# A change to a kernel

A Trainium2 kernel in Tile. Each change is traced through the code before it is run; then its result is given, and at the end why.

## The inputs

From the reference program:

~~~python
D_MODEL = 2048
BATCH = 1
SEQ = 512
DEPTH = 1
RNN_WIDTH = D_MODEL
RNN_BLOCKS = 16
CONV_WIDTH = 4
RG_C = 8.0
N_HEADS = 16
HEAD_DIM = D_MODEL // N_HEADS
KV_RANK = 512
IDX_HEADS = 16
IDX_DIM = 64
TOPK_MAX = 256
Q_BLOCK = 128
PEER_HEADS = 8
PEER_KEYS = 128
PEER_EXPERTS = PEER_KEYS * PEER_KEYS
PEER_QDIM = 256
PEER_TOPK = 16
PEER_CHUNK = 128
EPS = 1e-6
SPLITS = (RNN_WIDTH, N_HEADS * HEAD_DIM, KV_RANK, IDX_HEADS * IDX_DIM, IDX_DIM, IDX_HEADS, D_MODEL, D_MODEL)
IN_WIDTH = sum(SPLITS)
kernel_name = "hybrid_rglru_dsa_peer"
_drawn_inputs = setup_inputs
def setup_inputs(seed: int = 0) -> dict:
    key = jax.random.key(seed)
    ks = jax.random.split(key, 24)
    f32 = jnp.float32
    nrm = lambda k, shape, scale: jax.random.normal(k, shape, f32) * scale
    gain = lambda k, shape: 1.0 + 0.05 * jax.random.normal(k, shape, f32)
    bw = RNN_WIDTH // RNN_BLOCKS
    a_c = jax.random.uniform(ks[9], (DEPTH, RNN_WIDTH), f32, 0.9, 0.999)
    a = a_c ** (1.0 / RG_C)
    rg_lambda = jnp.log(a) - jnp.log1p(-a)
    return {
        "x": nrm(ks[0], (BATCH, SEQ, D_MODEL), 1.0),
        "norm_mix_g": gain(ks[1], (DEPTH, D_MODEL)),
        "w_in": nrm(ks[2], (DEPTH, D_MODEL, IN_WIDTH), D_MODEL ** -0.5),
        "conv_w": nrm(ks[3], (DEPTH, CONV_WIDTH, RNN_WIDTH), CONV_WIDTH ** -0.5),
        "conv_b": nrm(ks[4], (DEPTH, RNN_WIDTH), 0.02),
        "rg_wa": nrm(ks[5], (DEPTH, RNN_BLOCKS, bw, bw), bw ** -0.5),
        "rg_ba": nrm(ks[6], (DEPTH, RNN_WIDTH), 0.1),
        "rg_wx": nrm(ks[7], (DEPTH, RNN_BLOCKS, bw, bw), bw ** -0.5),
        "rg_bx": nrm(ks[8], (DEPTH, RNN_WIDTH), 0.1),
        "rg_lambda": rg_lambda,
        "kv_norm_g": gain(ks[10], (DEPTH, KV_RANK)),
        "w_uk": nrm(ks[11], (DEPTH, N_HEADS, KV_RANK, HEAD_DIM), KV_RANK ** -0.5),
        "w_uv": nrm(ks[12], (DEPTH, N_HEADS, KV_RANK, HEAD_DIM), KV_RANK ** -0.5),
        "idx_ln_g": gain(ks[13], (DEPTH, IDX_DIM)),
        "idx_ln_b": nrm(ks[14], (DEPTH, IDX_DIM), 0.02),
        "w_o": nrm(ks[15], (DEPTH, D_MODEL, D_MODEL), D_MODEL ** -0.5),
        "norm_ffn_g": gain(ks[16], (DEPTH, D_MODEL)),
        "peer_wq": nrm(ks[17], (DEPTH, D_MODEL, PEER_HEADS * PEER_QDIM), D_MODEL ** -0.5),
        "peer_keys1": nrm(ks[18], (DEPTH, PEER_KEYS, PEER_QDIM // 2), (PEER_QDIM // 2) ** -0.5),
        "peer_keys2": nrm(ks[19], (DEPTH, PEER_KEYS, PEER_QDIM // 2), (PEER_QDIM // 2) ** -0.5),
        "peer_u": nrm(ks[20], (DEPTH, PEER_EXPERTS, D_MODEL), D_MODEL ** -0.5),
        "peer_v": nrm(ks[21], (DEPTH, PEER_EXPERTS, D_MODEL), PEER_HEADS ** -0.5),
        "norm_final_g": gain(ks[22], (D_MODEL,)),
    }
def setup_inputs(seed=0):
    import zlib
    import numpy as np
    out = dict(_drawn_inputs(seed))
    spreads = {}
    factors = {'rg_ba': 3.35, 'kv_norm_g': 3.354, 'idx_ln_g': 2.763, 'idx_ln_b': 4.143, 'rg_bx': 4.19}
    for name, (base, spread) in spreads.items():
        noise = np.random.default_rng([zlib.crc32(name.encode()), seed]).standard_normal(out[name].shape)
        drawn = base * np.exp(spread * noise) if base else spread * noise
        out[name] = __import__('jax').numpy.asarray(drawn.astype(out[name].dtype))
    for name, factor in factors.items():
        out[name] = (out[name] * factor).astype(out[name].dtype)
    return out
~~~

## The kernel

This version passes the check below. Parts that the changes do not touch are left out, as marked.

~~~python
from collections import deque
from contextlib import ExitStack
import concourse.bass as bass
import concourse.tile as tile
from concourse import mybir
from concourse.masks import make_identity
F32 = mybir.dt.float32
F32R = mybir.dt.float32r
U32 = mybir.dt.uint32
BF16 = mybir.dt.bfloat16
AF = mybir.ActivationFunctionType
OP = mybir.AluOpType
AX = mybir.AxisListType
S = 512
# ... lines 15 to 23 stand in the diff
E_CONST = 2.718281828459045
BLOCKS = ((0, 0, 1, 16), (16, 1, 3, 8), (40, 4, 4, 4), (56, 8, 8, 1))
def bcast_row(ap, n):
    return bass.AP(tensor=ap.tensor, offset=ap.offset, ap=[[0, 128], [1, n]])
class Pieces:
    def __init__(self, nc, raws, parts, plan, split, load_ahead, split_ahead):
        self.nc, self.raws, self.parts, self.plan, self.split = nc, raws, parts, plan, split
        self.la, self.sa = load_ahead, split_ahead
        self.raw, self.out = {}, {}
        self.loaded = self.done = self.cur = 0
        self.after = {}
        self.extra = None
    def load_to(self, n):
# ... lines 37 to 43 stand in the diff
            for f in self.after.pop(self.loaded, ()):
                f()
            self.loaded += 1
    def split_to(self, n):
        while self.done < min(n, len(self.plan)):
            self.load_to(self.done + 1)
            r, w = self.raw.pop(self.done)
            hi = self.parts.tile([128, 1024], F32R, name="whi")
            lo = self.parts.tile([128, 1024], F32R, name="wlo")
            self.split(hi[:, :w], lo[:, :w], r[:, :w], self.plan[self.done][2])
            self.out[self.done] = (hi, lo)
            self.done += 1
    def next(self, key, ahead=None):
        assert self.plan[self.cur][0] == key, (self.plan[self.cur][0], key)
        i = self.cur
        self.cur += 1
        self.load_to(i + 1)
        self.split_to(i + 1 + (self.sa if ahead is None else ahead))
        self.load_to(i + 1 + self.la)
        return self.out.pop(i)
def program(tc, a, out):
# ... lines 65 to 67 left out
    def pool(stack, name, bufs=1, **kw):
        return stack.enter_context(tc.tile_pool(name=name, bufs=bufs, reuse_waits="tile", **kw))
# ... lines 70 to 72 left out
    big2 = pool(wide, "big2", side="right")
    raws = pool(root, "raws", 3)
# ... lines 75 to 84 left out
        (lo_eng or nc.vector).tensor_tensor(out=lo, in0=src, in1=hi.bitcast(F32), op=OP.subtract)
    plan = []
    V, G = nc.vector, nc.gpsimd
    for kp in range(KT):
        plan.append((("nat", kp), a["wnat"][:, kp], V))
    def plan_col(name, c, eng=V):
        for hf in range(2):
            plan.append(((name, c, hf), a[name][c, hf], eng))
    for c in range(40):
        plan_col("wt", c)
    for hd in range(16):
        plan_col("wt", 40 + 2 * hd)
        if hd % 2 == 0:
            for j in range(2):
                plan.append((("wukv", hd // 2, j), a["wukv"][hd // 2, j], V))
        plan_col("wt", 41 + 2 * hd)
    for n in range(4):
        for kp in range(8):
# ... lines 103 to 112 stand in the diff
        i0 = max(i for k, i in order if k == "u") + 1
        order += [("u", i) for i in range(i0, min(i0 + n, 128))]
    for kind, i in order:
        if kind == "u":
            for hf in range(2):
                plan.append((("u", i, hf), a["ut"][i, hf], G if i < GT0 else V))
        else:
            for pc in range(KT):
                plan.append((("v", i, pc), a["vt"][i, pc], V))
    W = Pieces(nc, raws, parts, plan, split, 5, 2)
    bg = deque()
    def step(n):
        if callable(n):
            n()
            return
        for _ in range(min(n, len(bg))):
            bg.popleft()()
    def flush():
# ... lines 131 to 135 left out
    def col_tile(name, c, xh, xl, p=None, fill=1, t0=0, mid=None):
        p = acc() if p is None else p
        for hf in range(2):
            whi, wlo = W.next((name, c, hf))
            for j in range(8):
                k = hf * 8 + j
                cs = slice(j * 128, (j + 1) * 128)
# ... lines 143 to 147 left out
    ident = consts.tile([128, 128], F32, name="ident")
    half = consts.tile([128, 1], F32, name="half")
    def rstd(v_out, ss, n, scale):
        nc.vector.tensor_scalar(v_out, ss, scale, EPS, op0=OP.mult, op1=OP.add)
        nc.gpsimd.tensor_tensor(out=v_out, in0=v_out, in1=half.to_broadcast([128, n]), op=OP.pow)
    def to_T(nat, th, tl, t, psum=tmp):
        for q in range(KT // 4):
            p = psum()
            for j in range(4):
                k = q * 4 + j
                nc.tensor.transpose(p[:, j * 128:(j + 1) * 128], nat[:, k * 128:(k + 1) * 128], ident)
            sl = (slice(None), slice(q * 4, q * 4 + 4), slice(t * 128, (t + 1) * 128))
            split(th[sl], tl[sl], p.rearrange("p (k t) -> p k t", k=4))
    xg = big.tile([128, KT, S], F32, name="xg", tag="M")
    xn = big2.tile([128, NT, D], F32, name="xn", tag="Tl")
    fst = ExitStack()
    fp = pool(fst, "fp")
    st = ExitStack()
    ixp = pool(st, "ixp")
    nat = pool(st, "nat")
    st0 = ExitStack()
    np_ = pool(st0, "norm", 3)
    H = {}
    rs = nat.tile([128, NT], F32, name="rs")
    gT = nat.tile([128, KT], F32, name="gmT")
    dr0 = pool(st, "dr0", space=bass.MemoryType.DRAM)
# ... lines 174 to 180 left out
    W.after = {0: [load_xt(1, 2)], 1: [load_xt(2, 4)], 2: [load_xt(4, 6), load_xn(0)], 3: [load_xn(1)],
               4: [load_xt(6, 8)], 5: [load_xn(2)], 6: [load_xt(8, 10)], 7: [load_xn(3)], 8: [load_xt(10, 12)],
               10: [load_xt(12, 14)], 11: [load_xt(14, 16)]}
    W.load_to(1)
    make_identity(nc, ident)
    nc.vector.memset(half, -0.5)
# ... lines 187 to 191 left out
    X = {}
# ... lines 193 to 195 left out
    def x_piece(k):
# ... lines 197 to 199 left out
        X[k] = xh, xl
    def x_stat(t):
        nc.scalar.activation(xn[:, t], xn[:, t], AF.Square, accum_out=rs[:, t:t + 1])
    def x_rstd():
        rsB = X["rs"] = nat.tile([128, S], F32, name="rsB", tag="zr")
        rstd(rs, rs, NT, 1.0 / D)
        nc.sync.dma_start(rsd.rearrange("(t p) -> p t", p=128), rs)
        nc.sync.dma_start(rsB, bass.AP(tensor=rsd.tensor, offset=rsd.offset, ap=[[0, 128], [1, S]]))
    def h_scale(k):
        if 0 <= k < KT:
            nc.vector.tensor_tensor(out=xg[:, k], in0=xg[:, k], in1=X["rs"], op=OP.mult)
# ... lines 211 to 226 left out
    W.split_to(1)
    x_gain(1)
    x_piece(1)
    W.split_to(2)
# ... lines 231 to 237 left out
    def load_consts():
        nc.sync.dma_start(kvg, bcast_row(a["kvg"], 512))
        nc.sync.dma_start(ig, bcast_row(a["idxg"], 64))
        nc.sync.dma_start(ib, bcast_row(a["idxb"], 64))
        nc.sync.dma_start(chan, a["chan"])
    W.after[13] = [load_consts]
    CW, CB, BA, BX, LAM = 0, 4, 5, 6, 7
# ... lines 245 to 248 left out
    def softplus0():
# ... lines 250 to 253 left out
        nc.gpsimd.tensor_tensor(out=lt[:, 1], in0=ebase.to_broadcast([128, 16]), in1=lt[:, 0], op=OP.pow)
    def softplus1():
        nc.vector.tensor_scalar(lt[:, 2], lt[:, 1], 2.0, None, op0=OP.add)
# ... lines 257 to 260 left out
        for k in range(8, -1, -1):
            nc.gpsimd.tensor_mul(lt[:, 4], lt[:, 4], lt[:, 3])
            nc.gpsimd.tensor_scalar(lt[:, 4], lt[:, 4], 1.0 / (2 * k + 1), None, op0=OP.add)
        nc.gpsimd.tensor_mul(lt[:, 4], lt[:, 4], lt[:, 2])
    def softplus2():
        nc.vector.tensor_scalar(lt[:, 5], chan[:, LAM], -1.0, 0.0, op0=OP.mult, op1=OP.max)
        nc.vector.scalar_tensor_tensor(sp[:, 0], lt[:, 4], 2.0, lt[:, 5], op0=OP.mult, op1=OP.add)
# ... lines 268 to 275 left out
    def nat_mm(kp, t, w):
        sl = slice(t * 128, (t + 1) * 128)
        for j in range(2):
            c = slice(j * 296, (j + 1) * 296)
            mm3(pk[t][j][:, :296], X[kp][0][:, sl], X[kp][1][:, sl], w[0][:, c], w[1][:, c], kp == 0, kp == KT - 1)
    HP0 = 9
    for kp in range(KT - 1):
        w = W.next(("nat", kp))
# ... lines 284 to 300 left out
    w14, w15 = w, W.next(("nat", KT - 1))
    for t in range(NT):
        nat_mm(KT - 2, t, w14)
        nat_mm(KT - 1, t, w15)
        nc.scalar.activation(nts[:, t, :296], pk[t][0][:, :296], AF.Copy, scale=rs[:, t:t + 1])
# ... lines 306 to 315 left out
    def kv_sq():
        nc.vector.tensor_scalar(wi, nts[:, :, 576:592], 2.0 ** -5, None, op0=OP.mult)
        nc.vector.tensor_reduce(out=ns[:, 1], in_=KI, axis=AX.X, op=OP.add)
        sq = nat.tile([128, 512], F32, name="sq")
        for t in range(NT):
            nc.scalar.activation(sq, CN[:, t], AF.Square, accum_out=ns[:, 0, t:t + 1])
        nc.vector.tensor_scalar(ns[:, 1], ns[:, 1], -1.0 / 64, None, op0=OP.mult)
        nc.vector.tensor_tensor(out=KI, in0=KI, in1=ns[:, 1, :, None].to_broadcast(B64), op=OP.add)
        nc.vector.tensor_tensor(out=k2[:, :, 1], in0=KI, in1=KI, op=OP.mult)
        nc.vector.tensor_reduce(out=ns[:, 2], in_=k2[:, :, 1], axis=AX.X, op=OP.add)
        rstd(ns[:, 2], ns[:, 2], NT, 1.0 / 64)
        rstd(ns[:, 0], ns[:, 0], NT, 1.0 / 512)
    def kv_ln():
        nc.vector.tensor_tensor(out=KI, in0=KI, in1=ns[:, 2, :, None].to_broadcast(B64), op=OP.mult)
        nc.vector.tensor_tensor(out=KI, in0=KI, in1=ig[:, None, :].to_broadcast(B64), op=OP.mult)
        for j in range(2):
            nc.vector.tensor_tensor(out=k2[:, :, j], in0=KI, in1=ib[:, None, :].to_broadcast(B64), op=OP.add)
# ... lines 333 to 335 left out
    def kv_T(t):
        sl = slice(t * 128, (t + 1) * 128)
        p = tmp()
        for j in range(4):
            nc.tensor.transpose(p[:, j * 128:(j + 1) * 128], CN[:, t, j * 128:(j + 1) * 128], ident)
        split(cTh[:, :, sl], cTl[:, :, sl], p.rearrange("p (k t) -> p k t", k=4))
        p2 = tmp()
        nc.tensor.transpose(p2[:, :128], k2[:, t].rearrange("p a d -> p (a d)"), ident)
        nc.scalar.copy(kH[:, sl], p2[:, :128])
        for e, r in enumerate((slice(0, 64), slice(64, 128))):
            nc.vector.tensor_tensor(out=kL[e][r, sl], in0=p2[r, :128], in1=kH[r, sl].bitcast(F32), op=OP.subtract)
    def scores(c, q):
        for i in range(1, NT):
            sl = slice((i - 1) * 128, i * 128)
            n = (i + 1) * 128
            for e in range(2):
# ... lines 352 to 355 left out
                r = ixp.tile([128, S], F32, name="r", bufs=2)
# ... lines 357 to 359 left out
                else:
                    nc.vector.scalar_tensor_tensor(mask[i], r[:, :n], wi[:, i, hd:hd + 1], mask[i],
                                                   op0=OP.mult, op1=OP.add)
    bg.extend([lambda: None, kv_sq, lambda: (kv_ln(), kv_rms()), lambda: (kv_T(0), kv_T(1)),
               lambda: (kv_T(2), kv_T(3))])
    wait = deque()
    for c in range(8):
        p = col_tile("wt", c, hTh, hTl, fill=1, t0=128)
        q = [ixp.tile([128, S - 128], F32R, name=f"qi{e}", bufs=3) for e in range(2)]
        ql = ixp.tile([128, S - 128], F32R, name="qil", bufs=2)
        h0, h1 = slice(0, 64), slice(64, 128)
# ... lines 371 to 376 left out
        if len(wait) > 1 or c > 2:
            scores(*wait.popleft())
        wait.append((c, q))
# ... lines 380 to 396 left out
    sel = deque([select] + [top8] * 16 + [selected])
    RP = {}
    def rt(name, w=S, dt=F32, bufs=1):
        return RP["p"].tile([128, w], dt, name=name, bufs=bufs)
    def rnn_in(n, pxr):
# ... lines 402 to 407 left out
        xc = rt("xc", bufs=2)
        nc.scalar.activation(xc, xb[:, 1:1 + S], AF.Identity, bias=chan[:, CB, n:n + 1],
                             scale=chan[:, CW, n:n + 1])
        for i in range(1, 4):
            nc.vector.scalar_tensor_tensor(xc, xb[:, 1 + i:1 + i + S], chan[:, CW + i, n:n + 1], xc,
                                           op0=OP.mult, op1=OP.add)
# ... lines 414 to 418 left out
    def rnn_gates(n, xc, xch, xcl, gwh, gwl, pgr):
# ... lines 420 to 424 left out
        def s1():
            nc.scalar.activation(thr, pr, AF.Tanh, bias=hb[:, 0, n:n + 1], scale=0.5)
            nc.scalar.activation(thi, pi, AF.Tanh, bias=hb[:, 1, n:n + 1], scale=0.5)
            nc.scalar.activation(thg, pgr, AF.Tanh, scale=0.5)
        def s2():
            nc.scalar.activation(e, thr, AF.Exp, bias=sp[:, 2, n:n + 1], scale=sp[:, 2, n:n + 1])
            nc.scalar.activation(T, thr, AF.Tanh, bias=sp[:, 1, n:n + 1], scale=sp[:, 1, n:n + 1])
            nc.vector.scalar_tensor_tensor(u, thi, 1.0, xc, op0=OP.add, op1=OP.mult)
            nc.vector.tensor_scalar(e, e, 0.5, 0.5, op0=OP.mult, op1=OP.add)
        def s3():
            nc.vector.scalar_tensor_tensor(av, T, 1.0, e, op0=OP.add, op1=OP.mult)
            nc.vector.scalar_tensor_tensor(av, av, 2.0, e, op0=OP.subtract, op1=OP.mult)
            nc.scalar.activation(T, T, AF.Sqrt)
        def s4():
            nc.vector.scalar_tensor_tensor(T, T, -1.0, av, op0=OP.mult, op1=OP.mult)
            nc.vector.tensor_scalar(av, av, -2.0, -1.0, op0=OP.mult, op1=OP.add)
            nc.vector.tensor_mul(u, u, T)
            nc.vector.tensor_tensor_scan(out=h, data0=av, data1=u, initial=0.0, op0=OP.mult, op1=OP.add)
            nc.vector.scalar_tensor_tensor(mixed[:, n], thg, 1.0, h, op0=OP.add, op1=OP.mult)
        bg.extend([s1, s2, s3, s4])
    pend = None
    for n in range(16):
        pxr = col_tile("wt", 8 + 2 * n, hTh, hTl, fill=1)
        if n == 0:
            while wait:
                scores(*wait.popleft())
            st.close()
# ... lines 452 to 459 left out
        for _ in range(2):
            if sel:
                bg.append(sel.popleft())
# ... lines 463 to 465 left out
    def qk_softmax(hd, qh, ql, kh, kl):
# ... lines 467 to 469 left out
        for i in range(NT):
            n = (i + 1) * 128
            m = max(n, 256)
            sl = slice(i * 128, (i + 1) * 128)
            pl = acc() if e and i < 2 else tmp()
            mm3(pl[:, :m], qh[:, sl], ql[:, sl], kh[:, e, :m], kl[:, e, :m], True, True)
            P = ap_.tile([128, n], F32, name=f"P{i}")
            sm = ap_.tile([128, 3], F32, name="sm", bufs=4)
            nc.vector.tensor_tensor_reduce(out=P, in0=pl[:, :n], in1=mask[i], scale=-(128 ** -0.5),
                                           scalar=3e38, op0=OP.add, op1=OP.min, accum_out=sm[:, 0:1])
            nc.scalar.activation(P, P, AF.Exp, bias=sm[:, 0:1], scale=-1.0, accum_out=sm[:, 1:2])
            Ps.append(P)
            SM.append(sm)
# ... lines 483 to 487 left out
    def p_T(Ps):
        PTh, PTl = AP_["PT"]
        for i in range(NT):
            n = (i + 1) * 128
            pt = tmp()
            for k in range(i + 1):
                nc.tensor.transpose(pt[:, k * 128:(k + 1) * 128], Ps[i][:, k * 128:(k + 1) * 128], ident)
# ... lines 495 to 497 left out
            split(dst(PTh), dst(PTl), pt[:, :n].rearrange("p (k q) -> p k q", q=128))
    def o_T(hd, vh, vl, thg):
# ... lines 500 to 502 left out
        for k in range(4):
            q0 = min(k * 128, 256)
            cs = slice(k * 384 + q0, k * 384 + S)
            vs = slice(e * 128, (e + 1) * 128)
            mm3(po[:, q0:], vh[:, k, vs], vl[:, k, vs], PTh[:, cs], PTl[:, cs], k == 0, k == 3)
        nc.vector.scalar_tensor_tensor(thg, thg, 1.0, po, op0=OP.add, op1=OP.mult)
        nc.gpsimd.tensor_tensor(out=mixed[:, hd], in0=mixed[:, hd], in1=thg, op=OP.add)
    last = None
    for hd in range(16):
        p = col_tile("wt", 40 + 2 * hd, hTh, hTl, fill=3)
        if hd == 0:
            while sel:
                bg.append(sel.popleft())
            flush()
            st2.close()
            st = ExitStack()
            ap_ = AP_["p"] = pool(st, "ap")
# ... lines 520 to 529 left out
        if hd % 2 == 0:
            ukh, ukl = W.next(("wukv", hd // 2, 0))
            kh = ap_.tile([128, 2, S], F32R, name="kh")
            kl = ap_.tile([128, 2, S], F32R, name="kl")
            for e in range(2):
                p = acc()
                for c in range(4):
                    cs = slice(c * 256 + e * 128, c * 256 + e * 128 + 128)
# ... lines 538 to 542 left out
            uvh, uvl = W.next(("wukv", hd // 2, 1))
            vh = ap_.tile([128, 4, 256], F32R, name="vh")
            vl = ap_.tile([128, 4, 256], F32R, name="vl")
            for t2 in range(2):
                p = acc()
                for t in range(2):
                    sl = slice((t2 * 2 + t) * 128, (t2 * 2 + t + 1) * 128)
                    for c in range(4):
                        cs = slice(c * 256, c * 256 + 256)
# ... lines 552 to 557 left out
        pg = col_tile("wt", 41 + 2 * hd, hTh, hTl, fill=3)
        thg = ap_.tile([128, S], F32, name="athg", bufs=2)
        nc.scalar.activation(thg, pg, AF.Tanh, scale=0.5)
        last = ((hd, vh, vl), Ps, thg)
    p_T(last[1])
    mTh = big2.tile([128, KT, S], F32R, name="mTh", tag="Th")
    mTl = big2.tile([128, KT, S], F32R, name="mTl", tag="Tl")
    for k in range(2):
        split(mTh[:, k], mTl[:, k], mixed[:, k])
    o_T(*last[0], last[2])
    for k in range(2, KT):
        split(mTh[:, k], mTl[:, k], mixed[:, k])
    st.close()
    fst.close()
    pe = ExitStack()
    dp = pool(pe, "dp")
    h2g = dp.tile([128, D], F32, name="h2g")
    ss = dp.tile([128, NT, 4], F32, name="ss2")
# ... lines 576 to 586 stand in the diff
    gf = xp.tile([128, D], F32, name="gf", bufs=1)
    nc.gpsimd.dma_start(gf, bcast_row(a["gffn"], D))
    rs4 = dp.tile([128, NT], F32, name="rs4")
    def h2_rstd(t):
        rs = rs4[:, t:t + 1]
        nc.gpsimd.tensor_scalar(rs, ss[:, t, 3:], 1.0 / D, rs, op0=OP.mult, op1=OP.add)
        nc.gpsimd.tensor_tensor(out=rs, in0=rs, in1=half, op=OP.pow)
    for t in range(NT):
        H[t] = h2g if t == 0 else xp.tile([128, D], F32, name="h2n", bufs=3)
    def h2_nat(t):
        a1, a2, a3 = slice(0, 1024), slice(1024, 1536), slice(1536, 2048)
        nc.scalar.activation(H[t][:, a1], H[t][:, a1], AF.Copy, scale=rs4[:, t:t + 1])
        nc.vector.tensor_scalar(H[t][:, a2], H[t][:, a2], rs4[:, t:t + 1], None, op0=OP.mult)
# ... lines 600 to 607 stand in the diff
        XS = []
        for t in range(NT):
            xs = xp.tile([128, 512], F32, name="xs")
            nc.sync.dma_start(xs, a["x"][t * 128:(t + 1) * 128, ns])
            XS.append(xs)
        def wo_mm(t, kp, whi, wlo):
            sl = slice(t * 128, (t + 1) * 128)
            for j in range(2):
                k = kp * 2 + j
                c = slice(j * 512, (j + 1) * 512)
                mm3(pa[t], mTh[:, k, sl], mTl[:, k, sl], whi[:, c], wlo[:, c], k == 0, k == KT - 1)
        def x1_out(t):
            X1[t] = x1A[:, ns] if t == 0 else xp.tile([128, 512], F32, name="x1t")
            nc.vector.scalar_tensor_tensor(X1[t], pa[t], 0.5, XS[t], op0=OP.mult, op1=OP.add)
            nc.scalar.activation(XS[t], X1[t], AF.Square, accum_out=ss[:, t, n:n + 1])
            if t:
                nc.gpsimd.dma_start(x1d[(t - 1) * 128:t * 128, ns], X1[t])
        late_ = 2 if n == 3 else 0
        for kp in range(8 - late_):
            w = W.next(("wo", n, kp))
            for t in range(NT):
                wo_mm(t, kp, *w)
        if late_:
            h2h, h2l = mTh, mTl
            ws = [W.next(("wo", n, 8 - late_ + j), 2 - j) for j in range(late_)]
            for t in range(NT):
# ... lines 634 to 637 left out
                if t >= 2:
                    to_T(H.pop(t - 2), h2h, h2l, t - 2, acc)
                h2_nat(t)
        else:
            for t in range(NT):
                x1_out(t)
            for t in range(NT):
                nc.vector.tensor_tensor(out=H[t][:, ns], in0=X1[t], in1=gf[:, ns], op=OP.mult)
        if n == 2:
            nc.vector.tensor_reduce(out=rs4, in_=ss[:, :, :3], axis=AX.X, op=OP.add)
            nc.vector.tensor_scalar(rs4, rs4, 1.0 / D, EPS, op0=OP.mult, op1=OP.add)
    p0 = acc()
    w0 = [W.next(("wq", 0, hf), 1 - hf) for hf in range(2)]
    def wq0(t0):
        for k in range(KT):
            cs = slice(k % 8 * 128, k % 8 * 128 + 128)
            mm3(p0[:, t0:t0 + 256], w0[k // 8][0][:, cs], w0[k // 8][1][:, cs], h2h[:, k, t0:t0 + 256],
                h2l[:, k, t0:t0 + 256], k == 0, k == KT - 1)
    to_T(H.pop(2), h2h, h2l, 2)
    wq0(0)
    to_T(H.pop(3), h2h, h2l, 3)
    W.split_to(W.cur + 1)
    wq0(256)
    xsp.close()
    NLO = 8192 // ND - KT
    hc = pool(pe, "hc")
    h2m = big.tile([128, 8192], F32R, name="h2m", tag="M")
    h2r = hc.tile([128, KT - NLO, ND], F32R, name="h2r")
    h2v = h2m[:, :(KT + NLO) * ND].rearrange("p (k t) -> p k t", t=ND)
    def dense(k):
# ... lines 668 to 675 stand in the diff
    rowno = kx.tile([128, 16, 16], BF16, name="rowno")
    nc.gpsimd.iota(rowno, pattern=[[1, 16], [0, 16]], base=0, channel_multiplier=0,
                   allow_small_or_imprecise_dtypes=True)
    iota = kx.tile([128, 128], F32, name="iota")
    nc.gpsimd.iota(iota, pattern=[[1, 128]], base=0, channel_multiplier=0, allow_small_or_imprecise_dtypes=True)
    idx = kx.tile([128, 2, NT, 8, 16], F32, name="idx")
    ga = kx.tile([128, NT, 8, 16], F32, name="ga")
    tk = pool(tks, "tk")
    bgb = deque()
    def wq_fill():
        for _ in range(4):
            if bg:
                bg.popleft()()
            if bgb:
                bgb.popleft()()
    B4 = [128, NT, 16, 16]
    def key_scores(c, qT):
        pss = tmp()
        for t in range(NT):
            nc.tensor.matmul(pss[:, t * 128:(t + 1) * 128], qT[:, t * 128:(t + 1) * 128], kT[:, c % 2],
                             start=True, stop=True)
        sc = tk.tile([128, NT, 128], F32, name="sc", bufs=2)
        nc.scalar.copy(sc, pss.rearrange("p (t k) -> p t k", t=NT))
        hd, hf = divmod(c, 2)
        if hf == 0:
            key_scores.v = tk.tile([128, 2, NT, 16], F32, name="v12", bufs=2)
            key_scores.i = tk.tile([128, 2, NT, 16], U32, name="i12", bufs=2)
        v12, i12 = key_scores.v, key_scores.i
        for r in range(2):
            s8 = slice(r * 8, r * 8 + 8)
# ... lines 706 to 716 left out
        if hf == 1:
            bg.append(lambda: merge(hd, v12, i12))
    def merge(hd, v12, i12):
        i12f = tk.tile([128, 2, NT, 16], BF16, name="i12f", bufs=2)
        cand = tk.tile([128, NT, 64], F32, name="cand", bufs=2)
        tv = tk.tile([128, NT, 16], F32, name="tv", bufs=2)
        tp = tk.tile([128, NT, 16], U32, name="tp", bufs=2)
        def c1():
            for o, a0, na, nb in BLOCKS:
                B = [128, NT, na, nb]
                nc.vector.tensor_tensor(out=cand[:, :, o:o + na * nb].rearrange("p t (a b) -> p t a b", a=na),
                                        in0=v12[:, 0, :, a0:a0 + na, None].to_broadcast(B),
                                        in1=v12[:, 1, :, None, :nb].to_broadcast(B), op=OP.add)
            nc.scalar.copy(i12f, i12)
        bgb.append(c1)
        cd = [cand[:, t] for t in range(NT)]
        for r in range(2):
            s8 = slice(r * 8, r * 8 + 8)
# ... lines 735 to 745 left out
        xi = tk.tile([128, 2, NT, 16], U32, name="xi")
        xf = tk.tile([128, 4, NT, 16], F32, name="xf")
        abf = tk.tile([128, 2, NT, 16], BF16, name="abf", bufs=2)
        gs = tk.tile([128, NT], F32, name="gs")
        gh = ga[:, :, hd]
        def d1():
# ... lines 752 to 758 left out
            nc.vector.scalar_tensor_tensor(xf[:, 0], xi[:, 0], -11.0, xi[:, 1], op0=OP.add, op1=OP.add)
            nc.vector.tensor_tensor(out=xf[:, 0], in0=xf[:, 0], in1=xf[:, 1], op=OP.add)
            nc.vector.tensor_scalar(xf[:, 1], xf[:, 0], 8.0, 8.0, op0=OP.mult, op1=OP.add)
            nc.vector.tensor_scalar(xf[:, 2], xf[:, 0], 4.0, 24.0, op0=OP.mult, op1=OP.add)
# ... lines 763 to 771 left out
                                    in1=rowno[:, None].to_broadcast(B4), op=OP.is_equal)
            (nc.vector if hd == 7 else nc.gpsimd).tensor_tensor(
                out=eqs[hf], in0=eqs[hf], in1=i12f[:, hf, :, :, None].to_broadcast(B4), op=OP.mult)
        def d3():
            nc.vector.tensor_reduce(out=gs, in_=gh, axis=AX.X, op=OP.add)
            nc.vector.reciprocal(gs, gs)
            nc.vector.tensor_tensor(out=gh, in0=gh, in1=gs[:, :, None].to_broadcast([128, NT, 16]), op=OP.mult)
        def d4(hf):
            nc.vector.tensor_reduce(out=idx[:, hf, :, hd], in_=eqs[hf].rearrange("p t e s -> p t s e"),
                                    axis=AX.X, op=OP.add)
        bgb.extend([d1, lambda: d2(0), lambda: d2(1), d3, lambda: d4(0), lambda: d4(1)])
    prev = None
    for c in range(16):
        p = col_tile("wq", c, h2h, h2l, fill=wq_fill) if c else p0
        if prev:
            key_scores(*prev)
        qT = tk.tile([128, S], F32, name="pqT", bufs=2)
        nc.scalar.copy(qT, p)
# ... lines 790 to 796 stand in the diff
    def u_tile(i, fill, mid=None):
        p = pw.tile([128, 512], F32, name="pw")
        for hf in range(2):
            whi, wlo = W.next(("u", i, hf))
            for j in range(8):
                k = hf * 8 + j
                cs = slice(j * 128, (j + 1) * 128)
                mm3(p[:, :ND], whi[:, cs], wlo[:, cs], *dense(k), k == 0, k == KT - 1)
                if mid and j % 2:
                    mid()
            step(fill)
        z = ep["z"].tile([128, ND], F32, name="z")
        nc.scalar.activation(z, p[:, :ND], AF.Gelu)
        if i < NZ:
            nc.scalar.dma_start(zd[i], z)
        else:
            ZR[i] = z
    def load_g(g):
        gi = GI[g] = ep["zp"].tile([128, NCH, 8, CH], F32, name="gi")
        nc.sync.dma_start(gi, gd[:, :, g * 8:g * 8 + 8].rearrange("c p i t -> p c i t"))
    def load_z(i):
        if i < NZ:
            z = ZR[i] = ep["z"].tile([128, ND], F32, name="z")
            nc.sync.dma_start(z, zd[i])
    def make_a(i):
        z = ZR.pop(i)
        zv = z.rearrange("p (c t) -> p c t", c=NCH)
        nc.vector.tensor_tensor(out=zv, in0=zv, in1=GI[i // 8][:, :, i % 8], op=OP.mult)
        ah = ep["zp"].tile([128, ND], F32R, name="ah", bufs=9)
        al = ep["zp"].tile([128, ND], F32R, name="al", bufs=9)
        split(ah, al, z)
        AR[i] = (ah, al)
    RES = {}
    def v_piece(g, pc):
        whi, wlo = W.next(("v", g, pc))
        res = pc % 4 == 3
        if res and g == 0:
            RES[pc] = pr.tile([128, 512], F32, name=f"pr{pc // 4}")
        p = RES[pc] if res else pw.tile([128, 512], F32, name="pw")
        for i in range(8):
            cs = slice(i * 128, i * 128 + 128)
            ah, al = AR[g * 8 + i]
            mm3(p[:, :ND], whi[:, cs], wlo[:, cs], ah, al, i == 0 and (not res or g == 0),
                i == 7 and (not res or g == NG - 1))
        yo = yT[:, pc // 4 * 3 + pc % 4] if not res else None
        if res and g == NG - 1:
            yo = RES[pc] = ep["z"].tile([128, ND], F32, name="z")
            nc.scalar.copy(yo, p[:, :ND])
        elif not res and g == 0:
            nc.scalar.copy(yo, p[:, :ND])
        elif not res:
            nc.vector.tensor_tensor(out=yo, in0=yo, in1=p[:, :ND], op=OP.add)
    early = ExitStack()
    def gT_prep(t):
        srcs = [idx[:, 0, t], idx[:, 1, t], ga[:, t]]
        pt = pgp.tile([128, 512], F32, name="pg")
        for j, s in enumerate(srcs):
            nc.tensor.transpose(pt[:, j * 128:(j + 1) * 128], s.rearrange("p h s -> p (h s)"), ident)
        o = ep["p"].tile([128, 3, 128], F32, name="gT", bufs=2)
        nc.scalar.copy(o, pt[:, :384].rearrange("p (a t) -> p a t", a=3))
        return o
    def g_batch(tok):
        c, b = divmod(tok - T0, CH)
        if b == 0:
            ep["stg"] = ep["p"].tile([128, 128, CH], F32, name="stg", bufs=2)
        stg = ep["stg"]
        if "gT" not in ep or tok % 128 == 0:
            ep["gT"] = gT_prep(tok // 128)
        iT = ep["gT"]
        j0 = tok % 128
        e1 = ep["p"].tile([128, 4, 128], F32, name="e1", bufs=3)
        e2 = ep["p"].tile([128, 4, 128], F32, name="e2", bufs=3)
# ... lines 869 to 875 left out
        P = []
        def mm():
# ... lines 878 to 880 left out
            P.append(p.rearrange("p (t i) -> p i t", t=4))
        def copy():
            nc.scalar.copy(stg[:, :, b:b + 4], P[0])
            if b + 4 == CH:
# ... lines 885 to 889 left out
    pw = pool(vps, "pw", 4, space=bass.MemoryType.PSUM)
    pgs = ExitStack()
    pgp = pool(pgs, "pgp", 3, space=bass.MemoryType.PSUM)
    GRATE = 0.5
    late = ExitStack()
    lp = pool(late, "late", side="right")
    zs = ExitStack()
    ep = {"z": pool(zs, "zearly", 2, side="right")}
    u_tile(0, wq_fill)
    u_tile(1, wq_fill)
    flush()
    while bgb:
        bgb.popleft()()
    exf = tk.tile([128, 128], F32, name="exf")
    ex1 = tk.tile([128, 128], U32, name="ex1")
    def expert(dst, t):
        nc.vector.scalar_tensor_tensor(exf, idx[:, 0, t].rearrange("p h s -> p (h s)"), 128.0,
                                       idx[:, 1, t].rearrange("p h s -> p (h s)"), op0=OP.mult, op1=OP.add)
        nc.vector.tensor_copy(dst, exf)
# ... lines 909 to 933 stand in the diff
            kind, w, s = seq[st_["issued"]]
            r = lp.tile([128, D], F32, name="rows", bufs=3)
            nc.gpsimd.indirect_dma_start(out=r, out_offset=None, in_=a[kind],
                                         in_offset=bass.IndirectOffsetOnAxis(ap=SETS[w][0][:, s:s + 1], axis=0))
            rows[st_["issued"]] = r
            st_["issued"] += 1
# ... lines 940 to 946 stand in the diff
            nc.vector.scalar_tensor_tensor(r, r, 1.0, hg, op0=OP.mult, op1=OP.mult, accum_out=zg[:, s:s + 1])
            if s % GS == GS - 1:
                sl = slice(s + 1 - GS, s + 1)
                nc.scalar.activation(zg[:, sl], zg[:, sl], AF.Gelu)
                nc.gpsimd.tensor_tensor(out=zg[:, sl], in0=zg[:, sl], in1=gs[:, sl], op=OP.mult)
        else:
            nc.vector.scalar_tensor_tensor(y, r, zg[:, s:s + 1], y, op0=OP.mult, op1=OP.add)
        st_["used"] += 1
    def gather(rate):
        st_["credit"] += rate
        while st_["credit"] >= 1 and st_["used"] < len(seq):
            st_["credit"] -= 1
            use()
    RG = 0.3
    def gather_g():
# ... lines 962 to 968 stand in the diff
    def g_mid():
        slot[0] += GRATE
        if slot[0] < 1:
            return
        slot[0] -= 1
        for steps in list(todo):
            steps.pop()()
        if todo and not todo[0]:
            todo.popleft()
        if toks:
            todo.append(g_batch(toks.popleft()))
    i = GT0
    while toks or todo:
        u_tile(i, gather_g, g_mid)
        i += 1
    pgs.close()
    pr = pool(vps, "pr", space=bass.MemoryType.PSUM)
    early.close()
    kxs.close()
    zs.close()
    ev = ExitStack()
# ... lines 990 to 1016 stand in the diff
            group = n + 1
            if n == NG - 1:
                break
            for pc in range(KT):
                if pc == 2:
                    load_g(n + 1)
                if pc == 9:
                    for j in range(8):
                        load_z(n * 8 + 8 + j)
                v_piece(n, pc)
# ... lines 1027 to 1088 stand in the diff
    ev.close()
    late.close()
    vps.close()
    pe.close()
    root.close()
def layout(inp):
    import numpy as np
    f = {k: np.asarray(v) for k, v in inp.items()}
    c = np.ascontiguousarray
    def tiles(w):
        n = w.shape[1] // 128
        return w.reshape(2, 8, 128, n, 128).transpose(3, 0, 2, 1, 4).reshape(n, 2, 128, 1024)
    w = f["w_in"][0]
    o = np.cumsum([0, 2048, 2048, 512, 1024, 64, 16, 2048, 2048])
    xr, q, ckv, qi, ki, wi, gr, ga = [w[:, o[i]:o[i + 1]] for i in range(8)]
    inter = lambda p, r: np.stack([tiles(p), tiles(r)], 1).reshape(32, 2, 128, 1024)
    d = {}
    d["x"] = c(f["x"][0])
    d["xt"] = c(f["x"][0].T.reshape(16, 128, 512).transpose(1, 0, 2))
    d["g_mix"] = c(f["norm_mix_g"][0].reshape(16, 128).T)
    d["wt"] = c(np.concatenate([tiles(qi), inter(xr, gr), inter(q, ga)], 0))
# ... lines 1110 to 1121 left out
    d["keysT"] = c(np.stack([f["peer_keys1"][0].T, f["peer_keys2"][0].T], 1))
# ... lines 1123 to 1126 left out
    d["gfin"] = c(f["norm_final_g"])
    return d
def kernel(**inputs):
# ... lines 1130 to 1135 left out
    for name, arr in data.items():
        arrays[f"in_{name}"] = arr
        aps[name] = nc.dram_tensor(f"in_{name}", arr.shape, mybir.dt.from_np(arr.dtype), kind="ExternalInput").ap()
    out = nc.dram_tensor("out_y", (S, D), F32, kind="ExternalOutput").ap()
# ... lines 1140 to 1142 left out
    return r.results[0]["out_y"].reshape(1, S, D)
~~~

## The check

Each version is built for the chip and then run in the instruction-level simulator with its race detector on. The run must end, and the outputs must be finite and agree with the reference within bounds. A version can fail by a data race, a semaphore race, a deadlock, NaN or inf, wrong values, a read of memory that it has not written, or a refusal by the build. The simulator fills memory that was never written with NaN and refuses most reads of bytes that still belong to an earlier tile. Tile gives a tile its slot at its first write; tiles of one tag take their slots in the order in which the code first writes them, while other ready work may be reordered; a deadlock over slots is found when the kernel is built. The race detector takes semaphore waits and drains, with what follows from them, as order. Queue order serves between TensorE's matmuls and transposes, except in the row-tile case below; on another engine it does not order a compute instruction's write after an earlier compute instruction's read, whatever the distance. It also counts as data races, when nothing orders them, two engines on one PSUM bank and 32-partition quadrant, reads included; two matmuls from different row tiles of one tiling mode into one bank and quadrant; and two Pool instructions in which different Q7 cores both read or both write the same 16 partitions, the cores being counted from each operand's start partition. A wait on an engine's compute instruction covers its earlier compute instructions. Most reads of SBUF or PSUM bytes last written under another tensor's name are refused, padding included.

## Change 1, to the kernel above

~~~diff
--- before.py
+++ after.py
@@ -15,9 +15,11 @@
 D = 2048
 KT = D // 128
 NT = S // 128
-R = 32
-T0 = 128 + R
+SETR = (32, 16)
+T0 = 128 + sum(SETR)
 ND = S - T0
+CH = 28
+NRAW2 = 2
 EPS = 1e-6
 NEG = -1e30
 SENT = -3e38
@@ -37,7 +39,7 @@
         while self.loaded < min(n, len(self.plan)):
             key, src, eng = self.plan[self.loaded]
             w = src.shape[-1]
-            pool_ = self.extra if self.extra and self.loaded % 4 == 3 else self.raws
+            pool_ = self.extra if self.extra and self.loaded % (3 + NRAW2) > 2 else self.raws
             r = pool_.tile([128, 1024], F32, name="raw")
             self.nc.sync.dma_start(r[:, :w], src)
             self.raw[self.loaded] = (r, w)
@@ -103,10 +105,11 @@
             plan.append((("wo", n, kp), a["wo"][n, kp], V))
     for c in range(16):
         plan_col("wq", c, G if c else V)
-    GT0 = 3
+    GT0 = 5
+    U0 = 34
     NG = 16
-    NZ = 38
-    order = [("u", i) for i in range(32)]
+    NZ = U0 + 6
+    order = [("u", i) for i in range(U0)]
     for g in range(NG):
         order.append(("v", g))
         n = 2 if g < 3 else 3 if g == 3 else 8
@@ -576,11 +579,14 @@
     ex = dp.tile([128, 128], U32, name="ex")
     ga0 = dp.tile([128, 128], F32, name="ga0")
     h2gB = dp.tile([128, D], F32, name="h2gB")
-    exB = dp.tile([128, R], U32, name="exB")
-    gaB = dp.tile([128, R], F32, name="gaB")
+    exB = [dp.tile([128, R], U32, name=f"ex{w}") for w, R in enumerate(SETR)]
+    gaB = [dp.tile([128, R], F32, name=f"ga{w}") for w, R in enumerate(SETR)]
+    kT = dp.tile([128, 2, 128], F32, name="kT")
+    nc.gpsimd.dma_start(kT, a["keysT"])
     x1A = dp.tile([128, D], F32, name="x1A")
     dram = pool(pe, "dram", space=bass.MemoryType.DRAM)
     x1d = dram.tile([S - 128, D], F32, name="x1d")
+    h2d = dram.tile([T0 - 128, D], F32, name="h2d")
     X1 = {}
     xsp = ExitStack()
     xp = pool(xsp, "xp", 4)
@@ -600,8 +606,7 @@
         nc.vector.scalar_tensor_tensor(H[t][:, a3], X1[t], rs4[:, t:t + 1], gf[:, a3],
                                        op0=OP.mult, op1=OP.mult)
         if t == 1:
-            for q in range(128 // R):
-                nc.gpsimd.dma_start(h2gB[q * R:(q + 1) * R], H[1][:R])
+            nc.gpsimd.dma_start(h2d, H[1][:T0 - 128])
     for n in range(4):
         ns = slice(n * 512, (n + 1) * 512)
         pa = [tmp() if n % 2 else acc() for t in range(NT)]
@@ -668,8 +673,6 @@
         return h2v[:, k], h2v[:, KT + k] if k < NLO else h2r[:, k - NLO]
     kxs, tks = ExitStack(), ExitStack()
     kx = pool(kxs, "kx")
-    kT = kx.tile([128, 2, 128], F32, name="kT")
-    nc.sync.dma_start(kT, a["keysT"])
     nc.gpsimd.dma_start(h2v[:, :KT], h2h[:, :, T0:])
     nc.gpsimd.dma_start(h2v[:, KT:], h2l[:, :NLO, T0:])
     nc.gpsimd.dma_start(h2r, h2l[:, NLO:, T0:])
@@ -790,7 +793,6 @@
         prev = (c, qT)
     vps = ExitStack()
     zd = dram.tile([NZ, 128, ND], F32, name="zd")
-    CH = 32
     NCH = ND // CH
     gd = dram.tile([NCH, 128, 128, CH], F32, name="gd")
     ZR, AR, GI = {}, {}, {}
@@ -909,25 +911,45 @@
     expert(ex, 0)
     nc.vector.tensor_copy(ga0, ga[:, 0].rearrange("p h s -> p (h s)"))
     expert(ex1, 1)
-    for q in range(128 // R):
-        ps_, ss_ = slice(q * R, (q + 1) * R), slice(q * R, (q + 1) * R)
-        nc.gpsimd.dma_start(exB[ps_], ex1[:R, ss_])
-        nc.gpsimd.dma_start(gaB[ps_], ga[:R, 1].rearrange("p h s -> p (h s)")[:, ss_])
+    for i in range(2, GT0):
+        u_tile(i, 0)
+    r0 = 0
+    for w, R in enumerate(SETR):
+        for q in range(128 // R):
+            ps_, ss_ = slice(q * R, (q + 1) * R), slice(q * R, (q + 1) * R)
+            nc.gpsimd.dma_start(exB[w][ps_], ex1[r0:r0 + R, ss_])
+            nc.gpsimd.dma_start(gaB[w][ps_], ga[r0:r0 + R, 1].rearrange("p h s -> p (h s)")[:, ss_])
+        r0 += R
     tks.close()
     ep["p"] = pool(early, "early")
     GS = 16
     yB = lp.tile([128, D], F32, name="yB")
-    nc.gpsimd.memset(yB, 0.0)
-    nc.gpsimd.dma_start(yB[:R], x1d[:R])
     zgA = lp.tile([128, 128], F32, name="zgA")
-    zgB = lp.tile([128, R], F32, name="zgB")
-    SETS = ((ex, h2g, ga0, zgA, x1A), (exB, h2gB, gaB, zgB, yB))
-    blocks = [(0, s) for s in range(0, 128, GS)] + [(1, s) for s in range(0, R, GS)]
+    zgB = [lp.tile([128, R], F32, name=f"zg{w}") for w, R in enumerate(SETR)]
+    SETS = [(ex, h2g, ga0, zgA, x1A, 128, 0)]
+    for w, R in enumerate(SETR):
+        SETS.append((exB[w], h2gB, gaB[w], zgB[w], (yB, h2gB)[w], R, 128 + sum(SETR[:w])))
+    blocks = []
+    for w, st in enumerate(SETS):
+        n = st[0].shape[1]
+        blocks += [(w, s) for s in range(0, n, GS)]
+    def set_input(w):
+        _, hg, _, _, _, R, row = SETS[w]
+        for q in range(128 // R):
+            nc.gpsimd.dma_start(hg[q * R:(q + 1) * R], h2d[row - 128:row - 128 + R])
+    def set_sum(w):
+        _, _, _, _, y, R, row = SETS[w]
+        nc.gpsimd.memset(y, 0.0)
+        nc.gpsimd.dma_start(y[:R], x1d[row - 128:row - 128 + R])
     seq = []
     for j in range(len(blocks) + 1):
         for kind, b in (("u", j), ("v", j - 1)):
             if 0 <= b < len(blocks):
                 seq += [(kind, blocks[b][0], blocks[b][1] + s) for s in range(GS)]
+    before = {0: [lambda: set_input(1), lambda: set_sum(1)]}
+    if len(SETS) > 2:
+        before[seq.index(("u", 1, SETR[0] - 1)) + 1] = [lambda: set_input(2)]
+        before[seq.index(("u", 2, SETR[1] - 1)) + 1] = [lambda: set_sum(2)]
     rows, st_ = {}, {"issued": 0, "used": 0, "credit": -1.5}
     def issue(n):
         while st_["issued"] < min(n, len(seq)):
@@ -940,7 +962,9 @@
     def use():
         k = st_["used"]
         kind, w, s = seq[k]
-        _, hg, gs, zg, y = SETS[w]
+        _, hg, gs, zg, y, _, _ = SETS[w]
+        for f in before.pop(k, ()):
+            f()
         issue(k + 3)
         r = rows.pop(k)
         if kind == "u":
@@ -962,7 +986,6 @@
         gather(RG)
     def gather_v():
         gather(rate)
-    u_tile(2, 0)
     issue(2)
     toks = deque(range(T0, S, 4))
     todo, slot = deque(), [0]
@@ -990,27 +1013,92 @@
     ep["zp"] = pool(ev, "zp", side="right")
     ep["z"] = pool(ev, "z", 8, side="right")
     yT = ep["zp"].tile([128, 12, ND], F32, name="yT")
-    W.extra = pool(ev, "raw2", side="right")
+    W.extra = pool(ev, "raw2", NRAW2, side="right")
     made = [0]
+    gl = h2g
+    CHK = [(T0 + c * 128, min(128, ND - c * 128)) for c in range((ND + 127) // 128)]
+    NS = len(SETS)
+    fs = lp.tile([128, NS + len(CHK), 4], F32, name="fs")
+    rf = lp.tile([128, NS + len(CHK)], F32, name="rf")
+    XD = []
+    side = deque((w, st[4], st[5], st[6]) for w, st in enumerate(SETS))
+    def side_load():
+        nc.gpsimd.dma_start(gl, bcast_row(a["gfin"], D))
+        for _, y, R, _ in list(side)[1:]:
+            n = 64
+            while n >= R:
+                x = lp.tile([128, D], F32, name="rows", bufs=3)
+                nc.gpsimd.dma_start(x[:n], y[n:2 * n])
+                nc.vector.tensor_tensor(out=y[:n], in0=y[:n], in1=x[:n], op=OP.add)
+                n //= 2
+        for row, P in CHK:
+            x = lp.tile([128, D], F32, name="rows", bufs=3)
+            nc.gpsimd.dma_start(x[:P], x1d[row - 128:row - 128 + P])
+            XD.append(x)
+    def side_out():
+        w = side.popleft()
+        for d in range(4):
+            normed(*w[:3], d)
+        final_out(*w)
+    def normed(w, X, P, d):
+        ds_ = slice(d * 512, (d + 1) * 512)
+        r = rf[:P, w:w + 1]
+        sq = ep["z"].tile([128, ND], F32, name="z")[:, :256].bitcast(BF16)
+        nc.scalar.activation(sq[:P], X[:P, ds_], AF.Square, accum_out=fs[:P, w, d:d + 1])
+        if d == 3:
+            nc.vector.tensor_scalar(r, fs[:P, w, 3:], 1.0 / D, r, op0=OP.mult, op1=OP.add)
+            nc.gpsimd.tensor_tensor(out=r, in0=r, in1=half[:P], op=OP.pow)
+        nc.vector.tensor_tensor(out=X[:P, ds_], in0=X[:P, ds_], in1=gl[:P, ds_], op=OP.mult)
+        if d == 2:
+            nc.vector.tensor_reduce(out=r, in_=fs[:P, w, :3], axis=AX.X, op=OP.add)
+            nc.vector.tensor_scalar(r, r, 1.0 / D, EPS, op0=OP.mult, op1=OP.add)
+    def final_out(w, X, P, row):
+        r = rf[:P, w:w + 1]
+        a0, a1 = slice(0, 1024), slice(1024, D)
+        nc.vector.tensor_scalar(X[:P, a0], X[:P, a0], r, None, op0=OP.mult)
+        nc.scalar.activation(X[:P, a1], X[:P, a1], AF.Copy, scale=r)
+        for a_ in (a0, a1):
+            nc.sync.dma_start(out[row:row + P, a_], X[:P, a_])
+    def quarter(d):
+        ds_ = slice(d * 512, (d + 1) * 512)
+        for c, (row, P) in enumerate(CHK):
+            pt = pw.tile([128, 512], F32, name="pw")
+            for j in range(4):
+                y = RES[d * 4 + 3] if j == 3 else yT[:, d * 3 + j]
+                nc.tensor.transpose(pt[:P, j * 128:(j + 1) * 128], y[:, c * 128:c * 128 + P], ident)
+            nc.vector.tensor_tensor(out=XD[c][:P, ds_], in0=XD[c][:P, ds_], in1=pt[:P], op=OP.add)
+            if d < 3:
+                normed(NS + c, XD[c], P, d)
+        if d == 3:
+            for c, (row, P) in enumerate(CHK):
+                normed(NS + c, XD[c], P, d)
+            for c, (row, P) in enumerate(CHK):
+                final_out(NS + c, XD[c], P, row)
     def make_some(n, stop):
         while n and made[0] < stop and made[0] in ZR:
             make_a(made[0])
             made[0] += 1
             n -= 1
     group = 0
-    assert i < 30
+    assert i < U0 - 2
     rate = (len(seq) - st_["used"]) / (2 * (124 - i) + KT * (NG - 1))
     for kind, n in order[i:]:
         if kind == "u":
-            if n == 29:
+            if n == U0 - 3:
                 load_g(0)
-            if n == 30:
+            if n == U0 - 2:
                 for j in range(8):
                     load_z(j)
             def fill():
                 gather_v()
-                make_some(2, min((group + 1) * 8, n))
+                make_some(3 if n < NZ else 1, min((group + 1) * 8, n))
             u_tile(n, fill)
+            if n == 124:
+                while st_["used"] < len(seq):
+                    use()
+                side_load()
+            if n > 124 and side:
+                side_out()
         else:
             make_some(8, n * 8 + 8)
             assert made[0] >= n * 8 + 8
@@ -1027,62 +1115,10 @@
                 step(gather_v)
             for j in range(8):
                 AR.pop(n * 8 + j)
-    while st_["used"] < len(seq):
-        use()
-    gl = h2g
-    nc.gpsimd.dma_start(gl, bcast_row(a["gfin"], D))
-    CHK = [(T0 + c * 128, min(128, ND - c * 128)) for c in range((ND + 127) // 128)]
-    fs = lp.tile([128, 2 + len(CHK), 4], F32, name="fs")
-    rf = lp.tile([128, 2 + len(CHK)], F32, name="rf")
-    n = 64
-    while n >= R:
-        nc.gpsimd.dma_start(h2gB[:n], yB[n:2 * n])
-        nc.vector.tensor_tensor(out=yB[:n], in0=yB[:n], in1=h2gB[:n], op=OP.add)
-        n //= 2
-    def normed(w, X, P, d):
-        ds_ = slice(d * 512, (d + 1) * 512)
-        r = rf[:P, w:w + 1]
-        sq = ep["zp"].tile([128, 512], BF16, name="sq")
-        nc.scalar.activation(sq[:P], X[:P, ds_], AF.Square, accum_out=fs[:P, w, d:d + 1])
-        nc.vector.tensor_tensor(out=X[:P, ds_], in0=X[:P, ds_], in1=gl[:P, ds_], op=OP.mult)
-        if d == 2:
-            nc.vector.tensor_reduce(out=r, in_=fs[:P, w, :3], axis=AX.X, op=OP.add)
-            nc.vector.tensor_scalar(r, r, 1.0 / D, EPS, op0=OP.mult, op1=OP.add)
-        if d == 3:
-            nc.gpsimd.tensor_scalar(r, fs[:P, w, 3:], 1.0 / D, r, op0=OP.mult, op1=OP.add)
-            nc.gpsimd.tensor_tensor(out=r, in0=r, in1=half[:P], op=OP.pow)
-    def final_out(w, X, P, row):
-        r = rf[:P, w:w + 1]
-        a0, a1 = slice(0, 1024), slice(1024, D)
-        nc.vector.tensor_scalar(X[:P, a0], X[:P, a0], r, None, op0=OP.mult)
-        nc.scalar.activation(X[:P, a1], X[:P, a1], AF.Copy, scale=r)
-        for a_ in (a0, a1):
-            nc.sync.dma_start(out[row:row + P, a_], X[:P, a_])
-    XD = []
-    for row, P in CHK:
-        x = lp.tile([128, D], F32, name="rows", bufs=3)
-        nc.gpsimd.dma_start(x[:P], x1d[row - 128:row - 128 + P])
-        XD.append(x)
-    side = deque([(0, x1A, 128, 0), (1, yB, R, 128)])
-    def quarter(d):
-        for c, (row, P) in enumerate(CHK):
-            pt = pw.tile([128, 512], F32, name="pw")
-            for j in range(4):
-                y = RES[d * 4 + 3] if j == 3 else yT[:, d * 3 + j]
-                nc.tensor.transpose(pt[:P, j * 128:(j + 1) * 128], y[:, c * 128:c * 128 + P], ident)
-            ds_ = slice(d * 512, (d + 1) * 512)
-            nc.vector.tensor_tensor(out=XD[c][:P, ds_], in0=XD[c][:P, ds_], in1=pt[:P], op=OP.add)
-            normed(2 + c, XD[c], P, d)
-            if d == 3:
-                final_out(2 + c, XD[c], P, row)
+    assert not side
     g = NG - 1
     for pc in range(KT):
         v_piece(g, pc)
-        if pc in (0, 5):
-            w = side.popleft()
-            for d in range(4):
-                normed(*w[:3], d)
-            final_out(*w)
         if pc % 4 == 0 and pc:
             quarter(pc // 4 - 1)
     quarter(3)
~~~

### Trace

1. Hunks in order.
- Constants: `SETR = (32, 16)`, `T0` 160→176, `ND` 352→336, `CH` 28, `NRAW2` 2.
- `load_to`: which raw pool takes a piece.
- Plan: `GT0` 5, `U0` 34, `NZ` 40.
- `dp`: two `exB`/`gaB` pairs, `kT` moved in, DRAM tile `h2d`.
- `h2_nat(1)`: one store to `h2d` instead of four to `h2gB`.
- `kT` and `CH` removed from their old places.
- Gather set-up: tiles 2 to 4 run early; `SETS`, `set_input`, `set_sum`, `before`.
- `use`: runs the `before` entries.
- `u_tile(2, 0)` removed.
- Tail: `raw2` 2 buffers, side outputs moved after tile 124, `sq` taken from tag `z`, make rate 3 or 1, last group without side work.

2. Shapes. `ND = 336`, so `NCH = 12` exactly. `NLO = 8192 // 336 - 16 = 8`; `h2v` covers 24*336 = 8064 of 8192 columns, and `h2r` is [128, 8, 336] from `h2l[:, 8:, 176:]`. `dense(k)` reads `h2v` up to index 23 and `h2r` 0 to 7. A product is 336 fp32 columns, inside one bank. All indices are written.

3. g batches. `toks` is 176, 180, ..., 508: 84 batches. Chunk 0 has b = 0, 4, ..., 24, and 24+4 = 28 = `CH` ends it. The last token, 508, gives c = 11, b = 24. `gT` is made at 176 (t = 1), 256 and 384, each a multiple of four above 176. `g_mid` runs 8 times per tile at rate 0.5, hence 4 slots per tile; 84 batches plus a few trailing slots take about 22 tiles from i = 5, ending near 27. `assert i < U0 - 2` means below 32, which holds. The inner lines of `g_batch` are left out.

4. Order. After u0..u33: v0 u34-35, v1 u36-37, v2 u38-39, v3 u40-42, v4 u43-50, and so on to v13 u115-122, v14 u123-127, v15. v4 needs tiles up to 39 and v14 up to 119; both exist. Plan and execution walk the same `order`.

5. Does tag `z` (8 buffers) jam? At n = 32 eight loads fill it. The fills inside `u_tile(32)` make 3+3 before its own z is written, so slots are free. v0, v1, v2 and v3 each load eight at pc 9; u34, u36 and u38 first make six. After v3 the slots hold 32..39; u40 makes 32 and 33, leaving 7 with z40; u41 leaves 6; u42 leaves 5. v4 makes the remaining two. From u43 at most two are made per tile, and the live count stays at 3 or below. `load_z(40..)` does nothing because `NZ = 40`. Every release precedes its waiter in the code. Tag `ah` has 9 buffers for at most 8 live tiles.

6. Raw pieces. With `% 5 > 2`, pieces 3 and 4 of every five go to `raw2`, which has two slots; the other three go to `raws`, which has three. At piece i loading stops at i+6 and splitting reaches i+3. A slot is reused five pieces later, after its split was issued. No cycle forms at the switch, since the old pieces sit in `raws` and are split in order.

7. Are the sets filled properly? w = 0 list entry: R = 32, four blocks, rows 0:32 of `ex1`, 32 slots each. w = 1: R = 16, eight blocks, rows 32:48, 16 slots each. All 128 partitions of both `exB` and `gaB` are written before `tks.close()`. `h2d` holds 48 rows from `H[1][:48]`, stored after the three parts of `h2_nat(1)`. `set_input(1)` reads rows 0:32, `set_input(2)` rows 32:48; each fills all 128 partitions of `h2gB`.

8. Suspicion: `h2gB` is both input and sum of set 2. Blocks are 8 + 2 + 1 = 11, `len(seq) = 352`. `set_input(2)` runs just after ("u", 1, 31), the last reader of set 1's input. `set_sum(2)` runs just after ("u", 2, 15), before v of block 9, which uses `yB`; v of set 2 is last. So the input is dead when the `memset` comes. The handoff is sound, and the tile is one name whose readers Tile tracks. `yB` gets its memset and `x1d` rows 0:32 at k = 0, before any set 1 use.

9. Gather rows. `issue(k + 3)` holds at most three `rows` tiles, as many as buffers. After u124 the loop drains `seq`. `side_load` then overwrites `h2g` with the gain; set 0's u products are long finished. The folds for R = 32 use n = 64, 32; for R = 16 they use 64, 32, 16; each goes through a fresh `rows` tile, released after its add. Then three XD tiles take the three slots and nothing later asks for one.

10. Side outputs. `side` has three entries, popped at n = 125, 126, 127; `assert not side` holds. Output rows are 0:128, 128:160, 160:176, then 176:304, 304:432, 432:512. `x1d` slices for the chunks are 48:176, 176:304, 304:384. Complete cover.

11. `normed`. At d = 2 the three sums plus EPS go into r; at d = 3 r = fs/D + r, then pow -0.5. The vector form has one immediate and one [P, 1] fp32 pointer, which the Trainium skill's Vector page allows. The Square is issued before the gain product; `quarter` calls d = 3 after its add. `fs` has 6 entries for indices 0 to 5.

12. `sq`: 256 fp32 columns viewed as 512 bf16, SBUF, only written. In the last group z holds at most four RES copies plus scratch. PSUM: `pw` 4 banks and `pr` 4 banks make 8.

13. Space in the last phase: `raw2` +4096 B, `kT` +1024 B, small index tiles about +200 B. Against that `yT` -768, z -512, ah/al -1152, gi -512, `sq` -1024, `h2r` -1920 (10752 against 12672), together -5888. The sum falls. In the w_o phase `kT` adds 1 KiB with `xp` open; that total cannot be formed. In the early phase `stg` shrinks by 4096 B.

14. Removing the old `u_tile(2, 0)` leaves tiles 2, 3 and 4 run once, then `i = GT0 = 5`. They use `zearly` and `pw`, both open; `step(0)` does nothing. `kT` is loaded well before `key_scores`, under its own name.

15. Weighing: no fault was met. The riskiest access is the reuse of `h2gB` as set 2's sum, closed by `before[seq.index(("u", 2, SETR[1] - 1)) + 1]`. What remains is the unformed space total of the w_o phase and the size-changing bitcast of a slice. The forecast is a pass.

Verdict before the run: it passes the check (chance of passing: 80 in 100).

### Result

The version deadlocked.

~~~text
DeadlockException: Deadlock detected!
Tile ga0_8669 (needed by I-12256, InstDMACopy from kernel.py::921) is waiting for a slot of tag 'ga0' (without tag= or offset=, a tile's tag is its name) of pool 'dp' (bufs=1); all of that tag's slots are held by ga0_8665.
Tile raw_12353 (needed by I-12354, InstDMACopy from kernel.py::44) is waiting for a slot of tag 'raw' (without tag= or offset=, a tile's tag is its name) of pool 'raws' (bufs=3); all of that tag's slots are held by raw_12196, raw_12226, raw_12300.
If the tiles on a line above must be live at the same time, raise bufs= for their tag or give some of them another tag.
  line 1176, in kernel: with tile.TileContext(nc) as tc:
~~~

## Trying a fix

The first line names tag `ga0` of pool `dp`, one slot: `ga0_8669` needs it and `ga0_8665` holds it. `ga0 = dp.tile([128, 128], ...)` is made first. Four tiles later, after `h2gB` and the two `exB` tiles, the change's `name=f"ga{w}"` yields `ga0` again at w = 0. The name is the tag. `ga0` is filled before the `gaB[0]` copies (line 921) and read later as `gs` of set 0 in `use`, so its release comes after the waiting copy in the code. The second line, three `raw` tiles held and `raw_12353` waiting at line 44, is likely a consequence. Both gate tiles stay live through the gathers, so set 1 needs its own tag. `ex0` and `ex1` in `dp` meet no namesake there, since the other `ex1` belongs to `tk`; `ga1` and the `zg` names are also single.

~~~diff
--- before.py
+++ after.py
@@ -581,5 +581,5 @@
     h2gB = dp.tile([128, D], F32, name="h2gB")
     exB = [dp.tile([128, R], U32, name=f"ex{w}") for w, R in enumerate(SETR)]
-    gaB = [dp.tile([128, R], F32, name=f"ga{w}") for w, R in enumerate(SETR)]
+    gaB = [dp.tile([128, R], F32, name=f"gaB{w}") for w, R in enumerate(SETR)]
     kT = dp.tile([128, 2, 128], F32, name="kT")
     nc.gpsimd.dma_start(kT, a["keysT"])
~~~

The tags become `gaB0` and `gaB1`, so the copies at line 921 no longer wait for set 0's gates, and the Pool work behind them can proceed. The new tag adds 128 bytes per partition to `dp`. The remaining risks are the w_o phase's space total, which rests partly on left-out lines, and a fault in the new tail that the deadlock hid, such as the `z` scratch or the folds. The recounted slots there hold, so a pass is likely. Chance of passing: 82 in 100.

The patched version passed the check.

The run confirms the cause: one changed line of names ends both waits, so the `raw` line, called only likely, depended on the `ga0` wait; its chain stays unshown. The patch cures the fault for the check and adds no order. It keeps the whole change and costs one separate slot of `dp`, 128 bytes per partition. Renaming `ga0` itself would serve too. The patched version was not run on a chip.

## Why change 1 failed

The message states the rule: without `tag=` or `offset=`, a tile's tag is its name, and tiles of one tag share its `bufs` slots. With one slot, the second tile's first write waits for the last use of the first. That cannot be met when this use comes later in the code and stands behind the waiting write. Before the change the single tile was named `gaB`, a name apart from `ga0`.

On a chip. The build stops while the instructions are being ordered, so no program exists and nothing reaches a chip.

The trace in hindsight. Step 7 went wrong. It asked whether the sets are "filled properly", counted rows and columns of `exB` and `gaB`, and took it that each list entry had storage of its own; it never evaluated `name=f"ga{w}"`. Step 1 had listed only "two `exB`/`gaB` pairs", without their tags. The context line `ga0 = dp.tile([128, 128], F32, name="ga0")` stands two lines above the first new line, in the same pool, and `(ex, h2g, ga0, zgA, x1A, 128, 0)` shows that this tile lives through set 0.

Step 6 concluded "No cycle forms at the switch". The patched version bears that out for the raw pools by themselves, as it left them unchanged and passed. Step 13 counted the small index tiles as separate space without looking at their tags, the same oversight. The deciding counts of steps 3, 5 and 9 hold.

To carry over. When a change builds tile names from a loop index, expand every name and compare it with the other names in the same pool. With no `tag=` or `offset=`, tiles of an equal name share the `bufs` slots. When more of them must be live at once than there are slots, as here two with `bufs=1`, the first write of a later tile waits for the last use of an earlier one, and the build can deadlock.
